# A change to a kernel

A Trainium2 kernel in raw Bass. Each change is traced through the code before it is run; then its result is given, and at the end why.

## The inputs

From the reference program:

~~~python
D_MODEL = 4096
BATCH = 1
SEQ = 256
DEPTH = 1
HEAD_DIM = 128
W_A = D_MODEL // 4
W_B = D_MODEL // 2
W_C = D_MODEL - W_A - W_B
D_MIX = W_A + W_B + W_C
H_A = W_A // HEAD_DIM
DQK_A = HEAD_DIM // 2
DV_A = HEAD_DIM
GATE_CAP = 15.0
H_B = W_B // HEAD_DIM
HKV_B = 4
Q_LORA = 896
IDX_H = 16
IDX_D = 64
TOPK = 256
QBLK = 128
H_C = W_C // HEAD_DIM
DK_C = HEAD_DIM
DV_C = HEAD_DIM
CONV_K = 4
CHUNK = 64
EPS = 1e-6
IN_SPLITS = (H_A * DQK_A, H_A * DQK_A, W_A, H_A, H_A, W_A, W_A,
             Q_LORA, HKV_B * HEAD_DIM, HKV_B * HEAD_DIM, IDX_D, IDX_H, W_B,
             3 * W_C, H_C, H_C, W_C)
N_IN = sum(IN_SPLITS)
kernel_name = "hymba_style_mlstm_dsa_gdn_hybrid"
_drawn_inputs = setup_inputs
def setup_inputs(seed: int = 0) -> dict:
    key = jax.random.key(seed)
    ks = jax.random.split(key, 18)
    f32 = jnp.float32
    L = DEPTH
    def nrm(k, shape, scale):
        return scale * jax.random.normal(k, shape, f32)
    x = jax.random.normal(ks[0], (BATCH, SEQ, D_MODEL), f32)
    norm_g = 1.0 + nrm(ks[1], (L, D_MODEL), 0.02)
    w_in = nrm(ks[2], (L, D_MODEL, N_IN), D_MODEL ** -0.5)
    w_out = nrm(ks[3], (L, D_MIX, D_MODEL), D_MIX ** -0.5)
    m_ib = nrm(ks[4], (L, H_A), 0.1)
    m_fb = 3.0 + nrm(ks[5], (L, H_A), 0.5)
    m_norm_g = 1.0 + nrm(ks[6], (L, W_A), 0.02)
    a_cq_g = 1.0 + nrm(ks[7], (L, Q_LORA), 0.02)
    a_wuq = nrm(ks[8], (L, Q_LORA, W_B), Q_LORA ** -0.5)
    a_wuqi = nrm(ks[9], (L, Q_LORA, IDX_H * IDX_D), Q_LORA ** -0.5)
    a_qn_g = 1.0 + nrm(ks[10], (L, HEAD_DIM), 0.02)
    a_kn_g = 1.0 + nrm(ks[11], (L, HEAD_DIM), 0.02)
    a_ki_g = 1.0 + nrm(ks[12], (L, IDX_D), 0.02)
    a_ki_b = nrm(ks[13], (L, IDX_D), 0.02)
    d_conv_w = nrm(ks[14], (L, CONV_K, 3 * W_C), CONV_K ** -0.5)
    d_a_log = jnp.log(jax.random.uniform(ks[15], (L, H_C), f32, 1.0, 16.0))
    dt = jnp.exp(jax.random.uniform(ks[16], (L, H_C), f32, math.log(1e-3), math.log(1e-1)))
    d_dt_bias = dt + jnp.log(-jnp.expm1(-dt))
    d_norm_g = 1.0 + nrm(ks[17], (L, DV_C), 0.02)
    return {"x": x, "norm_g": norm_g, "w_in": w_in, "w_out": w_out,
            "m_ib": m_ib, "m_fb": m_fb, "m_norm_g": m_norm_g,
            "a_cq_g": a_cq_g, "a_wuq": a_wuq, "a_wuqi": a_wuqi, "a_qn_g": a_qn_g,
            "a_kn_g": a_kn_g, "a_ki_g": a_ki_g, "a_ki_b": a_ki_b,
            "d_conv_w": d_conv_w, "d_a_log": d_a_log, "d_dt_bias": d_dt_bias, "d_norm_g": d_norm_g}
def setup_inputs(seed=0):
    import zlib
    import numpy as np
    out = dict(_drawn_inputs(seed))
    spreads = {}
    factors = {'norm_g': 3.459,
     'm_ib': 8.0,
     'm_norm_g': 8.0,
     'a_cq_g': 7.461,
     'a_qn_g': 8.0,
     'a_kn_g': 8.0,
     'a_ki_g': 7.654,
     'a_ki_b': 8.0,
     'd_norm_g': 8.0}
    for name, (base, spread) in spreads.items():
        noise = np.random.default_rng([zlib.crc32(name.encode()), seed]).standard_normal(out[name].shape)
        drawn = base * np.exp(spread * noise) if base else spread * noise
        out[name] = jnp.asarray(drawn.astype(out[name].dtype))
    for name, factor in factors.items():
        out[name] = (out[name] * factor).astype(out[name].dtype)
    return out
~~~

## The kernel

This version passes the check below. Parts that the changes do not touch are left out, as marked.

~~~python
from contextlib import ExitStack
import concourse.bass as bass
from concourse import mybir
F32 = mybir.dt.float32
F32R = mybir.dt.float32r
BF16 = mybir.dt.bfloat16
ALU = mybir.AluOpType
ACT = mybir.ActivationFunctionType
AX_X = mybir.AxisListType.X
P = 128
D = 4096
SEQ = 256
M = SEQ // P
KT = D // P
HEAD = 128
W_A, W_B, W_C = D // 4, D // 2, D // 4
H_A, H_B, H_C = W_A // HEAD, W_B // HEAD, W_C // HEAD
DQK = HEAD // 2
GATE_CAP = 15.0
HKV = 4
GRP = H_B // HKV
Q_LORA = 896
QKT = Q_LORA // P
IDX_H, IDX_D = 16, 64
TOPK = min(256, SEQ // 4)
CONV_K = 4
EPS = 1e-6
NEG = -1e30
# ... lines 29 to 31 left out
C_AV = C_AK + H_A * DQK
C_AI = C_AV + W_A
C_AO = C_AI + 2 * H_A
C_AZ = C_AO + W_A
C_BCQ = C_AZ + W_A
C_BK = C_BCQ + Q_LORA
C_BV = C_BK + HKV * HEAD
C_BKI = C_BV + HKV * HEAD
C_BZ = C_BKI + IDX_D + IDX_H
C_CQKV = C_BZ + W_B
C_CB = C_CQKV + 3 * W_C
C_CZ = C_CB + 2 * H_C
N_IN = C_CZ + W_C
G_AI, G_AF, G_CB, G_CA, G_KI, G_WI, G_W = 0, 8, 16, 24, 32, 96, 112
R_NORM, R_CQ, R_QN, R_KN, R_KIG, R_KIB, R_MN, R_DN, R_N = 0, 32, 39, 40, 41, 42, 43, 51, 52
N_TAP = CONV_K * 3 * W_C // P
CH = 3 * W_C // P
RAW_BUFS = 4
# ... lines 50 to 55 stand in the diff
UNITS = [(hg, m) for hg in range(H_C // 4) for m in range(M)]
USES = {"par": 2, "gt": 2, "gb": 1, "kx": 1, "conv": 1, "cn": 1, "ca": 2, "cg": 2, "ct": 1, "cm": 1, "cu": 1, "cv": 1,
        "ck": 1, "cs": 1, "cr": 1, "co": 2, "bt": 1, "bkt": 2, "bit": 2, "bsc": 2, "bqt": 2, "bs": 1, "bp": 1,
        "bo": 1, "at": 2, "ae": 2, "ap": 1, "yt": 1}
def plan():
    wide = 2
    blocks = []
    def block(kind, arg, operand, kts, per, width, matrix, col):
        blocks.append(dict(kind=kind, arg=arg, operand=operand, kts=kts, per=per, width=width, matrix=matrix,
                           col=col))
    full = list(range(KT))
    def project(kind, arg, col, width=512):
# ... lines 68 to 78 stand in the diff
        project("silu", W_A + 512 * j, C_BZ + 512 * j)
    for j in range(2):
# ... lines 81 to 93 left out
    chunks, last = [], []
    for b, blk in enumerate(blocks):
# ... lines 96 to 99 left out
    def end(kind, arg=0):
        return next(last[b] for b, x in enumerate(blocks) if x["kind"] == kind and x["arg"] == arg)
    def weave(at, pieces, every=1):
        for piece in pieces:
            woven[at] += [] if piece is None else piece if isinstance(piece, list) else [piece]
            at += every
        return at
    for b, x in enumerate(blocks):
        woven[last[b]].append(("evac", b))
# ... lines 109 to 121 stand in the diff
            at = weave(at, [("ct", (u, lv)), ("cm", (u, lv)), ("cu", (u, lv))])
        at = weave(at, [("cv", u), ("ck", u) if m == 0 else ("cs", u), ("cr", u), ("co", u), ("cy", u), None])
    at = max(at, end("bkv", 512) + 1)
    at = weave(at, [("bn", 0), None, ("bkn", 0), None, None] + [("bt", i) for i in range(4)] + [("bkt", 0)])
    assert at <= end("silu", W_A + 512 * 3) + 1, (at, end("silu", W_A + 512 * 3))
    at = weave(end("bi", 0) + 1, [("bit", 0)] + [("bsc", (0, p)) for p in range(4)])
    at = weave(max(at, end("bi", 1) + 1), [("bit", 1)] + [("bsc", (1, p)) for p in range(4)])
    for m in range(M):
        at = weave(at, [("btk", (m, i)) for i in range(0, TOPK // 8, 3 - m)] + [("bts", (m, 0)), ("bts", (m, 1))])
    assert at <= end("bq", 0) + 1, (at, end("bq", 0))
    for g in range(HKV):
        at = weave(end("bq", g) + 1, [("bqn", g), None, None, ("bqt", g)])
# ... lines 134 to 140 left out
    at = end("av", 1) + 2
    for h in range(H_A):
        at = weave(at, [("ae", h), None, None, ("ap", h), None, None, ("ay", h), None])
    at = weave(at + 1, [("yt", i) for i in range(4)], 2)
    assert at <= end("out1", 7), (at, end("out1", 7))
    use, order = 0, {}
    for slot in woven:
        for i, (name, arg) in enumerate(slot):
# ... lines 149 to 152 left out
def hybrid_kernel(nc, x, norm_g, w_in, w_out, m_ib, m_fb, m_norm_g, a_cq_g, a_wuq, a_wuqi, a_qn_g, a_kn_g,
                  a_ki_g, a_ki_b, d_conv_w, d_a_log, d_dt_bias, d_norm_g, out):
    blocks, chunks, last, woven, _ = plan()
# ... lines 156 to 162 left out
    x_dram = x[0].rearrange("(m p) d -> p m d", p=P)
    out_dram = out[0].rearrange("(m p) d -> p m d", p=P)
    with ExitStack() as ctx:
        def sb(name, shape, dt=F32, stack=ctx):
# ... lines 167 to 172 stand in the diff
        op_lo = sb("op_lo", [P, KT, SEQ], F32R)
# ... lines 174 to 190 stand in the diff
        hcol = sb("hcol", [8, 8])
        eps = sb("eps", [P, 1])
        ssq = sb("ssq", [P, M, NX // M])
# ... lines 194 to 204 stand in the diff
            [("cT", [P, CH, SEQ], F32)] + [(n, [P, 4, P], F32) for n in
             ("c_kb", "c_gam", "c_at", "c_bt", "c_u", "c_v", "c_kd")])
# ... lines 207 to 213 left out
        a_s, a_qT, a_kT, a_v, a_m, a_p, a_h, a_sq, acc0 = region(
            [("a_s", [P, M, 512], F32), ("a_qT", [P, 4, SEQ], F32), ("a_kT", [P, 4, SEQ], F32),
             ("a_v", [P, M, H_A, HEAD + 1], F32), ("a_m", [P, 3 * P], F32), ("a_p", [P, 3 * P], F32),
# ... lines 217 to 223 stand in the diff
        head_ready = sem("head_ready")
# ... lines 225 to 230 left out
        acc_ready = sem("acc_ready")
# ... lines 232 to 237 left out
        g_act = sem("g_act")
# ... lines 239 to 248 stand in the diff
        c_u0 = sem("c_u0")
# ... lines 250 to 262 left out
        a_y = sem("a_y")
# ... lines 264 to 270 stand in the diff
            k0, n = kts[0], len(kts)
            blk = blocks[b]
# ... lines 273 to 283 stand in the diff
            return tensor[:, c % SPLIT_BUFS, 0:len(kts) * blocks[b]["width"]]
        def bank(use):
            return mix[use % 4]
        def wait_filled(eng, use):
            eng.wait_ge(filled[use % 4], use // 4 + 1)
        def wait_emptied(eng, use):
            if use >= 4:
                eng.wait_ge(emptied[use % 4], use // 4)
# ... lines 292 to 295 left out
        use_of = {(name, arg): U0 + use for slot in woven for name, arg, use in slot}
        def wait_read(eng, name, arg, i=0):
            use = use_of[name, arg] + i
            eng.wait_ge(emptied[use % 4], use // 4 + 1)
        def wait_stored(eng, kind, arg=0):
            b = next(i for i, x_ in enumerate(blocks) if x_["kind"] == kind and x_["arg"] == arg)
            eng.wait_ge(acc_read[b % 2], b // 2 + 1)
        def conv_stage(j):
            return y[:, :, W_A + 512 * (j % 2):W_A + 512 * (j % 2) + 512]
        def c_square(i):
            return kv[:, 0, 512 * (i % 2):512 * (i % 2) + 512]
# ... lines 307 to 310 left out
        def out_acc(n):
            return acc0[:, :, 512 * n:512 * n + 512] if n < 2 else y[:, :, 512 * n:512 * n + 512]
        def y_gain(kt):
            if kt < W_A // P:
                return par[:, R_MN + kt:R_MN + kt + 1]
            return par[:, R_DN:R_DN + 1] if kt >= (W_A + W_B) // P else None
# ... lines 317 to 324 stand in the diff
                for dst, src in raw_dmas(c):
                    sp.dma_start(dst, src).then_inc(raw_ready[c % RAW_BUFS], 16)
            sp.dma_start(norm_in[0:32, :], norm_g[0].rearrange("(r p) -> r p", p=P)).then_inc(norm_in_ready, 16)
# ... lines 328 to 338 stand in the diff
            for r, a in ((R_KIG, a_ki_g), (R_KIB, a_ki_b)):
                for i in range(2):
                    sp.dma_start(par_in[r - R_CQ:r - R_CQ + 1, i * IDX_D:(i + 1) * IDX_D], a).then_inc(par_in_ready, 16)
            sp.dma_start(tap_in[0:N_TAP, :], d_conv_w[0].rearrange("t (c p) -> (t c) p", p=P)).then_inc(
# ... lines 343 to 350 stand in the diff
            steps = [0]
            def step(ins):
                steps[0] += 1
                ins.then_inc(pool_step, 1)
                pool.wait_ge(pool_step, steps[0])
            def select(view, op, fill, base, pattern, cm):
                step(nc.gpsimd.affine_select(out=view, in_=view, compare_op=op, fill=fill, base=base,
                                             pattern=pattern, channel_multiplier=cm))
# ... lines 359 to 371 stand in the diff
            select(low[:], ALU.is_ge, NEG, 0, [[-1, P]], 1)
# ... lines 373 to 382 left out
            nc.gpsimd.engine_nop().then_inc(const_ready, 1)
            wait_read(pool, "bo", (HKV - 1, 2))
            for n in range(D // 512):
                if 512 * n == W_A:
# ... lines 387 to 396 stand in the diff
                ins.then_inc(filled[use % 4], 1)
            def turn(dst, src, n=P):
                return nc.tensor.transpose(dst, src, ident[0:n, 0:n])
            def chunk(c):
                b, kts = chunks[c]
                blk = blocks[b]
# ... lines 403 to 405 left out
                pe.wait_ge(lo_ready, c + 1)
# ... lines 407 to 413 stand in the diff
                    if blk["operand"] == "cq":
# ... lines 415 to 427 stand in the diff
                else:
# ... lines 429 to 435 stand in the diff
                        wait_emptied(pe, u)
# ... lines 437 to 453 left out
            def conv(i, use):
                wait_stored(pe, "conv", i // 2)
                wait_emptied(pe, use)
                for j in range(2):
                    for m in range(M):
                        ins = turn(bank(use)[:, j * SEQ + m * P:j * SEQ + m * P + P],
# ... lines 460 to 480 stand in the diff
                        h = 4 * hg + a
# ... lines 482 to 484 left out
            def ct(arg, use):
# ... lines 486 to 488 left out
                else:
                    wait_read(pe, "cu", (u, lv - 1))
# ... lines 491 to 499 left out
            def cm(arg, use):
                u, lv = arg
                wait_read(pe, "ct", arg)
# ... lines 503 to 608 left out
            def ae(h, use):
                half = slice(64 * (h % 2), 64 * (h % 2) + 64)
                for i in range(2):
                    wait_read(pe, "at", 0, i)
                    wait_read(pe, "at", 1, i)
                for i in range(2):
# ... lines 615 to 623 stand in the diff
                        ins = nc.tensor.matmul(b[:, SEQ:3 * P], a_kT[half, h // 2, P:SEQ],
# ... lines 625 to 637 left out
            def yt(i, use):
                if i < 4:
                    pe.wait_ge(a_y, H_A)
# ... lines 641 to 656 left out
            pieces = dict(par=par_columns, gt=gt, gb=gb, kx=kx, conv=conv, cn=cn, ca=ca, cg=cg, ct=ct, cm=cm, cu=cu, cv=cv, ck=ck,
                          cs=cs, cr=cr, co=co, bt=bt, bkt=bkt, bit=bit, bsc=bsc, bqt=bqt, bs=bs, bp=bp, bo=bo,
# ... lines 659 to 665 stand in the diff
                        ins = turn(bank(use)[:, j * SEQ + m * P:j * SEQ + m * P + P],
                                   xs[:, m, (2 * i + j) * P:(2 * i + j) * P + P])
                end_fill(ins, use)
            pe.wait_ge(const_ready, 1)
# ... lines 670 to 673 left out
            for c in range(len(chunks)):
# ... lines 675 to 677 left out
                if c == NX:
                    pe.wait_ge(const_ready, 2)
# ... lines 680 to 683 left out
        def _(act):
            steps = [0]
            func = nc.scalar.activation
            def step(ins):
                steps[0] += 1
                ins.then_inc(act_step, 1)
                act.wait_ge(act_step, steps[0])
            def done_bank(ins, use):
                ins.then_inc(emptied[use % 4], 1)
            def split_hi(c):
                act.wait_ge(raw_ready[c % RAW_BUFS], raw_count(c))
                if c >= SPLIT_BUFS:
                    d = c - SPLIT_BUFS
                    b = chunks[d][0]
                    if d == last[b]:
                        act.wait_ge(acc_ready, b + 1)
# ... lines 700 to 702 left out
                func(split_ap(w_hi, c), w_raw[:, c % RAW_BUFS, 0:n], ACT.Copy).then_inc(hi_ready, 1)
            def evac(b, _):
# ... lines 705 to 709 left out
                act.wait_ge(acc_ready, b + 1)
                if kind in ("silu", "ao", "az"):
                    for m in range(M):
                        dst = acc[b % 2][m][:] if kind == "az" else y[:, m, arg:arg + 512]
                        ins = func(dst, acc[b % 2][m][:], ACT.Sigmoid if kind == "ao" else ACT.Silu,
                                   scale=rstd[:, m:m + 1])
                        if m == 0:
                            step(ins)
                    ins.then_inc(az_ready if kind == "az" else acc_read[b % 2], 1)
                    return
# ... lines 720 to 730 stand in the diff
                        dst = qs[:, m, :]
                    elif kind == "aqk":
                        dst = a_s[:, m, :]
                    else:
                        dst = a_v[:, m, 4 * arg:4 * arg + 4, 0:HEAD]
# ... lines 736 to 743 left out
            def gt(_, use):
# ... lines 745 to 747 left out
                func(rows[:, 0, :], b[0:8, 0:SEQ], ACT.Tanh, bias=hcol[:, 4:5], scale=1 / GATE_CAP).then_inc(g_act, 1)
# ... lines 749 to 752 left out
                func(rows[:, 1, :], rows[:, 1, :], ACT.Ln, bias=1.0).then_inc(g_act, 1)
                wait_filled(act, use + 1)
                b = bank(use + 1)
                func(rows[:, 3, :], b[0:8, 0:SEQ], ACT.Exp, scale=-1.0).then_inc(g_act, 1)
                done_bank(func(rows[:, 2, :], b[0:8, SEQ:2 * SEQ], ACT.Identity, bias=hcol[:, 3:4]), use + 1)
            def g2(_, use):
                act.wait_ge(g_dve, 1)
                step(func(rows[:, 4, :], rows[:, 4, :], ACT.Exp, scale=-1.0))
                func(rows[:, 4, :], rows[:, 4, :], ACT.Ln, bias=1.0).then_inc(g_act, 1)
            def g4(_, use):
                act.wait_ge(g_dve, 2)
                func(rows[:, 5, 0:P], rows[:, 2, 0:P], ACT.Exp, bias=rows[:, 2, P - 1:P], scale=-1.0).then_inc(
                    g_rows, 1)
                act.wait_ge(g_dve, 3)
                func(rows[:, 4, :], rows[:, 4, :], ACT.Exp).then_inc(g_rows, 1)
# ... lines 768 to 773 stand in the diff
                for j in range(2):
                    c = 2 * i + j
                    ins = func(cT[:, c, :], bank(use)[:, j * SEQ:j * SEQ + SEQ], ACT.Copy,
                               scale=par[:, R_N + 3 * CH + c:R_N + 3 * CH + c + 1])
                ins.then_inc(conv_y, 1)
                wait_read(act, "conv", i)
                t = cT[:, 2 * i:2 * i + 2, :].rearrange("p c t -> p (c t)")
# ... lines 781 to 788 stand in the diff
            def ce(i, use):
                wait_read(act, "cn", i)
                func(c_norm(i), c_norm(i), ACT.Exp, scale=-0.5).then_inc(c_r, 1)
            def ca(u, use):
                hg, m = UNITS[u]
                wait_read(act, "ca", u, 1)
# ... lines 795 to 820 left out
            def co(u, use):
# ... lines 822 to 826 left out
                else:
                    for a in range(4):
                        ins = func(c_kb[:, a, :], bank(use + 1)[:, a * P:a * P + P], ACT.Copy,
                                   scale=gder[:, 2 + m, 4 * hg + a:4 * hg + a + 1])
                    done_bank(ins, use + 1)
                wait_read(act, "co", u)
# ... lines 833 to 839 stand in the diff
                        step(ins)
# ... lines 841 to 848 left out
            def head_norms(n):
                for m in range(M):
                    src = kv[:, m, 0:512] if n == 0 else qs[:, m, :]
                    func(b_sq[:, m * 512:m * 512 + 512], src, ACT.Square).then_inc(b_sq_ready, 1)
# ... lines 853 to 900 left out
            def ae(h, use):
                wait_read(act, "ae", h)
                func(a_m[:, 0:SEQ], a_m[:, 0:SEQ], ACT.Exp, bias=gcol[:, 5, h:h + 1])
                func(a_m[:, SEQ:3 * P], a_m[:, SEQ:3 * P], ACT.Exp, bias=gcol[:, 6, h:h + 1]).then_inc(a_exp, 1)
# ... lines 905 to 911 left out
            def yt(i, use):
                wait_filled(act, use)
                for j in range(2):
                    kt = 2 * i + j
                    gain = y_gain(kt)
# ... lines 917 to 923 stand in the diff
                use = 1 + i
                wait_filled(act, use)
                for j in range(2):
                    kt = 2 * i + j
                    ins = func(op_hi[:, kt, :], bank(use)[:, j * SEQ:j * SEQ + SEQ], ACT.Copy,
                               scale=par[:, R_NORM + kt:R_NORM + kt + 1])
# ... lines 930 to 938 stand in the diff
                split_hi(c)
            for c in range(len(chunks)):
# ... lines 941 to 944 left out
                if c < NX - 1:
                    x_square(c)
                    if c == NX - 2:
# ... lines 948 to 951 left out
                        act.wait_ge(const_ready, 2)
# ... lines 953 to 956 left out
        def _(dve):
            steps = [0]
            vec = nc.vector
            def step(ins, but=0):
                steps[0] += 1
                ins.then_inc(dve_step, 1)
                dve.wait_ge(dve_step, steps[0] - but)
            def done_bank(ins, use):
                ins.then_inc(emptied[use % 4], 1)
            def split_lo(c):
                dve.wait_ge(hi_ready, c + 1)
                n = len(chunks[c][1]) * blocks[chunks[c][0]]["width"]
                vec.tensor_tensor(split_ap(w_lo, c), w_raw[:, c % RAW_BUFS, 0:n], split_ap(w_hi, c).bitcast(F32),
                                  ALU.subtract).then_inc(lo_ready, 1)
            def evac(b, _):
                blk = blocks[b]
                kind, arg = blk["kind"], blk["arg"]
                if kind == "out1":
                    dve.wait_ge(acc_ready, b + 1)
                    dve.wait_ge(x_again[arg], 16)
                    for m in range(M):
                        ins = vec.tensor_tensor(out_acc(arg)[:, m, :], acc[b % 2][m][:], out_acc(arg)[:, m, :],
                                                ALU.add)
# ... lines 980 to 985 stand in the diff
                        ins = vec.tensor_tensor(out_acc(arg)[:, m, :], acc[b % 2][m][:], out_acc(arg)[:, m, :],
# ... lines 987 to 1013 left out
            def g1(_, use):
# ... lines 1015 to 1017 left out
                wait_read(dve, "gt", 0, 1)
                vec.scalar_tensor_tensor(rows[:, 4, :], rows[:, 2, :], -1.0, rows[:, 2, :], ALU.mult,
                                         ALU.max).then_inc(g_dve, 1)
            def g3(_, use):
                dve.wait_ge(g_act, 4)
                step(vec.scalar_tensor_tensor(rows[:, 2, :], rows[:, 2, :], 0.0, rows[:, 4, :], ALU.max, ALU.add))
# ... lines 1024 to 1036 stand in the diff
                step(vec.tensor_tensor_scan(rows[:, 1, :], rows[:, 0, :], rows[:, 0, :], 0.0, ALU.max, ALU.max))
                step(vec.tensor_scalar(rows[:, 1, :], rows[:, 1, :], -1.0, None, ALU.mult))
                vec.tensor_tensor(rows[:, 4, :], rows[:, 4, :], rows[:, 1, :], ALU.add).then_inc(g_dve, 1)
            def gb(_, use):
                wait_filled(dve, use)
                done_bank(vec.tensor_copy(gcol[:].rearrange("p a b -> p (a b)"), bank(use)[:, 0:72]), use)
                dve.wait_ge(emptied[use % 4], use // 4 + 1)
                vec.tensor_scalar(gder[:, 0:2, :], gcol[:, 0:2, :], -1.0, None, ALU.mult).then_inc(g_cols, 1)
# ... lines 1045 to 1052 stand in the diff
                    step(vec.bn_stats(st[:, 32:38], small[:, m, G_KI:G_KI + IDX_D]))
                    step(vec.bn_aggr(st[:, 38:40], st[:, 32:38]))
                    step(vec.tensor_copy(st[:, 18 + m:19 + m], st[:, 38:39]))
                    step(vec.tensor_copy(st[:, 20 + m:21 + m], st[:, 39:40]))
            def kr(_, use):
# ... lines 1058 to 1069 left out
            def conv(i, use):
                dve.wait_ge(conv_y, i + 1)
                for d in range(1, CONV_K):
                    for j in range(2):
                        c = 2 * i + j
                        row = R_N + (CONV_K - 1 - d) * CH + c
                        ins = vec.scalar_tensor_tensor(cT[:, c, d:SEQ], bank(use)[:, j * SEQ:j * SEQ + SEQ - d],
                                                       par[:, row:row + 1], cT[:, c, d:SEQ], ALU.mult, ALU.add)
# ... lines 1078 to 1083 stand in the diff
                t = cT[:, 2 * i:2 * i + 2, :].rearrange("p c t -> p (c t)")
                if i < 4:
                    ins = vec.scalar_tensor_tensor(t, t, HEAD ** -0.5, g, ALU.mult, ALU.mult)
                else:
                    ins = vec.tensor_tensor(t, t, g, ALU.mult)
# ... lines 1089 to 1101 stand in the diff
                    wait_filled(dve, use + i)
                    done_bank(vec.tensor_tensor(dst[:], bank(use + i)[:].rearrange("p (a b) -> p a b", a=4), c_gam[:],
# ... lines 1104 to 1106 left out
                vec.tensor_tensor(c_u[:], ident[:].unsqueeze(1).to_broadcast([P, 4, P]), c_u[:],
                                  ALU.subtract).then_inc(c_u0, 1)
# ... lines 1109 to 1213 left out
            def bts(arg, use):
                m, part = arg
                cols = slice(0, P) if m == 0 else slice(P, 3 * P)
                w = P * (m + 1)
                work = b_s[:, 0:w]
# ... lines 1219 to 1225 stand in the diff
                    diag = sc[:, 2 * m * P:2 * m * P + P]
# ... lines 1227 to 1254 left out
            def at(j, use):
                if j == 0:
# ... lines 1257 to 1264 stand in the diff
            def ap(h, use):
# ... lines 1266 to 1298 left out
            def par_columns(_, use):
# ... lines 1300 to 1306 stand in the diff
                use = 1 + i
                dve.wait_ge(x_hi_ready, i + 1)
                for j in range(2):
                    kt = 2 * i + j
# ... lines 1311 to 1320 left out
            for c in range(len(chunks)):
# ... lines 1322 to 1325 left out
                if c == NX - 1:
                    dve.wait_ge(ss_ready, NX)
                    step(vec.tensor_reduce(rstd[:], ssq[:], AX_X, ALU.add))
                    rsqrt_mean(rstd[:], D, rstd_ready)
                    dve.wait_ge(const_ready, 2)
# ... lines 1331 to 1347 left out
    for i, (shape, dtype) in enumerate(_OUTS):
# ... lines 1349 to 1353 left out
~~~

## The check

Each version is built for the chip and then run in the instruction-level simulator with its race detector on. The run must end, and the outputs must be finite and agree with the reference within bounds. A version can fail by a data race, a semaphore race, a deadlock, NaN or inf, wrong values, a read of memory that it has not written, or a refusal by the build. The simulator fills memory that was never written with NaN and refuses most reads of bytes that still belong to an earlier tile.

## Change 1, to the kernel above

~~~diff
--- before.py
+++ after.py
@@ -50,6 +50,7 @@
 SPLIT_BUFS = 4
 AHEAD = SPLIT_BUFS - 1
 NX = KT // 2
+X_PARTS = [(0, SEQ), (SEQ, 512)] + [(q, q + 512) for q in range(512, D, 512)]
 RSQRT = 1597463007.0
 NEWTON = 3
 LEVELS = 7
@@ -68,11 +69,10 @@
         block(kind, arg, "h", full, wide, width, "w_in", col)
     for j in range(6):
         project("conv", j, C_CQKV + 512 * j)
-    block("gates", 0, "h", full, 8, G_W, "w_in", 0)
+    project("gates", 512, C_BCQ + 512, Q_LORA - 512 + G_W)
     for j in range(2):
         project("silu", W_A + W_B + 512 * j, C_CZ + 512 * j)
     project("cq", 0, C_BCQ)
-    project("cq", 512, C_BCQ + 512, Q_LORA - 512)
     project("bkv", 0, C_BK)
     project("bkv", 512, C_BV)
     for j in range(4):
@@ -109,13 +109,12 @@
     woven[NX - 1].append(("par", 0))
     for j in range(6):
         at = weave(end("conv", j) + 2, [("conv", 2 * j), ("conv", 2 * j + 1)], 6)
-    g = end("gates") + 2
-    weave(g, [("gt", 0), ("kn", 0), ("kr", 0), ("g1", 0), ("g2", 0), None, ("g3", 0), ("kd", 0), ("g4", 0), ("kx", 0),
-              ("gb", 0)])
-    at = weave(max(at, g + 4), [("csq", 0)])
-    for i in range(8):
-        at = weave(at, [([("csq", i + 1)] if i < 7 else []) + [("cn", i)]])
-    at = weave(at, [None] + [("ce", i) for i in range(8)])
+    g = end("gates", 512) + 2
+    g_end = weave(g, [("gt", 0), ("g1", 0), ("g2", 0), ("kn", 0), ("g3", 0), ("kr", 0), ("g4", 0), ("kd", 0), ("gb", 0),
+                      ("kx", 0), ("gs", 0)]) + 1
+    for i in range(9):
+        at = weave(at, [([("csq", i)] if i < 8 else []) + ([("cn", i - 1)] if i > 0 else [])])
+    at = max(weave(at, [None] + [("ce", i) for i in range(8)]), g_end)
     for u, (hg, m) in enumerate(UNITS):
         at = weave(at, [("ca", u), ("cg", u), None])
         for lv in range(1, LEVELS):
@@ -167,6 +166,9 @@
             return stack.enter_context(nc.sbuf_tensor(name, shape, dt))
         def sem(name):
             return ctx.enter_context(nc.semaphore(name))
+        def region(names):
+            with ExitStack() as stack:
+                return [sb(n, s, d, stack) for n, s, d in names]
         acc = [[ctx.enter_context(nc.psum_tensor(f"acc{b}{m}", [P, 512], F32)) for m in range(M)] for b in range(2)]
         mix = [ctx.enter_context(nc.psum_tensor(f"mix{b}", [P, 512], F32)) for b in range(4)]
         op_hi = sb("op_hi", [P, KT, SEQ], F32R)
@@ -174,17 +176,20 @@
         w_raw = sb("w_raw", [P, RAW_BUFS, 1024])
         w_hi = sb("w_hi", [P, SPLIT_BUFS, 1024], F32R)
         w_lo = sb("w_lo", [P, SPLIT_BUFS, 1024], F32R)
+        _, csq_hi, _, csq_lo = region([("y_0", [P, W_A + 1024], F32), ("csq_hi", [P, 2, 512], F32R),
+                                       ("y_1", [P, D - 1024], F32), ("csq_lo", [P, 2, 512], F32R)])
         y = sb("y", [P, M, D])
         kv = sb("kv", [P, M, 1024])
         ident = sb("ident", [P, P])
-        ones = sb("ones", [P, P])
-        sel = sb("sel", [8, 8, P])
+        ones = sb("ones", [P, P], F32R)
+        sel = sb("sel", [8, 8, P], F32R)
         level = sb("level", [P, LEVELS, P], BF16)
-        tri = sb("tri", [P, 3, P], BF16)
+        tri = sb("tri", [P, 2, P], BF16)
         cap = sb("cap", [P, P], BF16)
         low = sb("low", [P, P], BF16)
         par = sb("par", [P, R_N + N_TAP])
         small = sb("small", [P, M, G_W])
+        rows_r, = region([("rows_r", [8, 6, SEQ], F32R)])
         rows = sb("rows", [8, 6, SEQ])
         gcol = sb("gcol", [P, 9, 8])
         gder = sb("gder", [P, 6, 8])
@@ -194,11 +199,9 @@
         rstd = sb("rstd", [P, M])
         newton = sb("newton", [P, 8])
         newton2 = sb("newton2", [P, 8])
+        newton_act = sb("newton_act", [P, 1])
         st = sb("st", [P, 48])
         kiT = sb("kiT", [P, SEQ])
-        def region(names):
-            with ExitStack() as stack:
-                return [sb(n, s, d, stack) for n, s, d in names]
         xs, norm_in = region([("xs", [P, M, D], F32), ("norm_in", [P, P], F32)])
         _, par_in, tap_in = region([("xs_", [P, M, D + P], F32), ("par_in", [P, P], F32), ("tap_in", [P, P], F32)])
         cT, c_kb, c_gam, c_at, c_bt, c_u, c_v, c_kd = region(
@@ -217,7 +220,7 @@
              ("a_h", [P, M, P], F32), ("a_sq", [P, P], F32), ("acc0", [P, M, W_A], F32)])
         par_in_ready = sem("par_in_ready")
         norm_in_ready = sem("norm_in_ready")
-        x_ready = [sem(f"x_ready{q}") for q in range(8)]
+        x_ready = [sem(f"x_ready{q}") for q in range(len(X_PARTS))]
         raw_ready = [sem(f"raw_ready{b}") for b in range(RAW_BUFS)]
         const_ready = sem("const_ready")
         pool_step = sem("pool_step")
@@ -239,10 +242,13 @@
         g_dve = sem("g_dve")
         g_rows = sem("g_rows")
         g_cols = sem("g_cols")
+        g_hi = sem("g_hi")
+        g_split = sem("g_split")
         k_dup = sem("k_dup")
         conv_y = sem("conv_y")
         conv_ready = sem("conv_ready")
         c_sq = sem("c_sq")
+        c_sq_lo = sem("c_sq_lo")
         c_r = sem("c_r")
         c_nd = sem("c_nd")
         c_gam_ready = sem("c_gam_ready")
@@ -264,7 +270,10 @@
         a_ss = sem("a_ss")
         y_hi_ready = sem("y_hi_ready")
         x_again = [sem(f"x_again{n}") for n in range(D // 512)]
+        last_half = sem("last_half")
+        last_out = sem("last_out")
         out_done = sem("out_done")
+        last_done = sem("last_done")
         block = ctx.enter_context(nc.Block())
         def raw_dmas(c):
             b, kts = chunks[c]
@@ -273,11 +282,13 @@
             dst = w_raw[:, c % RAW_BUFS, 0:n * blk["width"]].rearrange("p (k n) -> p k n", k=n)
             src = matrix[blk["matrix"]][:, k0:k0 + n, :]
             if blk["kind"] == "gates":
+                g0 = blk["width"] - G_W
                 return [(dst[:, :, g:g + w], src[:, :, col:col + w]) for g, col, w in
-                        ((G_AI, C_AI, 16), (G_CB, C_CB, 16), (G_KI, C_BKI, IDX_D + IDX_H))]
+                        ((0, blk["col"], g0), (g0 + G_AI, C_AI, 2 * H_A), (g0 + G_CB, C_CB, 2 * H_C),
+                         (g0 + G_KI, C_BKI, IDX_D + IDX_H))]
             return [(dst, src[:, :, blk["col"]:blk["col"] + blk["width"]])]
         def raw_count(c):
-            return 16 * sum(3 if blocks[chunks[i][0]]["kind"] == "gates" else 1
+            return 16 * sum(4 if blocks[chunks[i][0]]["kind"] == "gates" else 1
                             for i in range(c % RAW_BUFS, c + 1, RAW_BUFS))
         def split_ap(tensor, c):
             b, kts = chunks[c]
@@ -317,8 +328,8 @@
         @block.sync
         def _(sp):
             def x_piece(q):
-                sp.dma_start(xs[:, :, 512 * q:512 * q + 512], x_dram[:, :, 512 * q:512 * q + 512]).then_inc(
-                    x_ready[q], 16)
+                a, z = X_PARTS[q]
+                sp.dma_start(xs[:, :, a:z], x_dram[:, :, a:z]).then_inc(x_ready[q], 16)
             def weights(c):
                 if c >= RAW_BUFS:
                     sp.wait_ge(lo_ready, c - RAW_BUFS + 1)
@@ -328,11 +339,10 @@
             x_piece(0)
             weights(0)
             x_piece(1)
-            weights(1)
-            for q in range(2, 8):
-                x_piece(q)
-                if q < RAW_BUFS:
-                    weights(q)
+            for c in range(1, NX - 2):
+                weights(c)
+                if c % 2 == 1:
+                    x_piece((c + 3) // 2)
             for r, a in ((R_CQ, a_cq_g[0].rearrange("(r p) -> r p", p=P)), (R_QN, a_qn_g), (R_KN, a_kn_g),
                          (R_MN, m_norm_g[0].rearrange("(r p) -> r p", p=P)), (R_DN, d_norm_g)):
                 sp.dma_start(par_in[r - R_CQ:r - R_CQ + a.shape[0], :], a).then_inc(par_in_ready, 16)
@@ -343,8 +353,13 @@
                 par_in_ready, 16)
             for i, a in enumerate((m_ib, m_fb, d_a_log, d_dt_bias)):
                 sp.dma_start(hcol[:, i:i + 1], a.rearrange("o h -> h o")).then_inc(par_in_ready, 16)
-            for c in range(RAW_BUFS, len(chunks)):
+            for c in range(NX - 2, len(chunks)):
                 weights(c)
+            for m in range(M):
+                sp.wait_ge(last_out, m + 1)
+                n = D - 512
+                sp.dma_start(out_dram[:, m, n:D], out_acc(n // 512)[:, m, :]).then_inc(last_done, 16)
+            sp.wait_ge(last_done, 16 * M)
         PAR_DMAS = 16 * 14
         @block.gpsimd
         def _(pool):
@@ -359,13 +374,12 @@
             step(nc.gpsimd.memset(ident[:], 0.0))
             select(ident[:], ALU.not_equal, 1.0, 0, [[-1, P]], 1)
             nc.gpsimd.engine_nop().then_inc(const_ready, 1)
-            step(nc.gpsimd.memset(ones[:], 1.0))
+            step(nc.gpsimd.memset(ones[:].bitcast(F32), 1.0))
             step(nc.gpsimd.memset(eps[:], EPS))
-            step(nc.gpsimd.memset(sel[:], 0.0))
+            step(nc.gpsimd.memset(sel[:].bitcast(F32), 0.0))
             select(sel[:], ALU.not_equal, 1.0, 0, [[-1, 8], [0, P]], 1)
             step(nc.gpsimd.memset(tri[:], 0.0))
-            for i in (0, 2):
-                select(tri[:, i, :], ALU.is_ge, NEG, 0, [[1, P]], -1)
+            select(tri[:, 0, :], ALU.is_ge, NEG, 0, [[1, P]], -1)
             step(nc.gpsimd.memset(cap[:], BIG))
             select(cap[:], ALU.is_ge, -BIG, 0, [[-1, P]], 1)
             step(nc.gpsimd.memset(low[:], 0.0))
@@ -387,10 +401,10 @@
                     for i in range(12, 16):
                         wait_read(pool, "yt", i)
                 pool.dma_start(out_acc(n), x_dram[:, :, 512 * n:512 * n + 512]).then_inc(x_again[n], 16)
-            for n in range(D // 512):
+            for n in range(D // 512 - 1):
                 wait_stored(pool, "out2", n)
                 pool.dma_start(out_dram[:, :, 512 * n:512 * n + 512], out_acc(n)).then_inc(out_done, 16)
-            pool.wait_ge(out_done, 16 * (D // 512))
+            pool.wait_ge(out_done, 16 * (D // 512 - 1))
         @block.tensor
         def _(pe):
             def end_fill(ins, use):
@@ -407,7 +421,11 @@
                 hi, lo = {"h": (op_hi, op_lo), "cq": (cq_hi, cq_lo), "y": (op_hi, op_lo)}[blk["operand"]]
                 hv = split_ap(w_hi, c).rearrange("p (k n) -> p k n", k=len(kts))
                 lv = split_ap(w_lo, c).rearrange("p (k n) -> p k n", k=len(kts))
-                for i, kt in enumerate(kts):
+                if c == len(chunks) - 1:
+                    order = [(i, kt, [m]) for m in range(M) for i, kt in enumerate(kts)]
+                else:
+                    order = [(i, kt, range(M)) for i, kt in enumerate(kts)]
+                for i, kt, ms in order:
                     if b == 0:
                         use = 1 + kt // 2
                         pe.wait_ge(emptied[use % 4], use // 4 + 1)
@@ -415,13 +433,15 @@
                         wait_read(pe, "bt", kt // 2)
                     if blk["kind"] in ("out1", "out2") and blk["arg"] == 0:
                         wait_read(pe, "yt", kt // 2)
-                    for m in range(M):
+                    for m in ms:
                         o = acc[b % 2][m][:, 0:w]
                         tok = slice(m * P, m * P + P)
                         nc.tensor.matmul(o, hi[:, kt, tok], hv[:, i, :], start=(kt == blk["kts"][0]), stop=False)
                         nc.tensor.matmul(o, hi[:, kt, tok], lv[:, i, :], start=False, stop=False)
                         last_mm = nc.tensor.matmul(o, lo[:, kt, tok], hv[:, i, :], start=False,
                                                    stop=(kt == blk["kts"][-1]))
+                        if c == len(chunks) - 1 and m == 0 and kt == kts[-1]:
+                            last_mm.then_inc(last_half, 1)
                 if c == last[b]:
                     last_mm.then_inc(acc_ready, 1)
                     pe_done[0] += 1
@@ -429,7 +449,7 @@
                     last_mm.then_inc(split_used, 1)
             pe_done = [0]
             def gt(_, use):
-                wait_stored(pe, "gates")
+                wait_stored(pe, "gates", 512)
                 for i in range(4):
                     u = use + i // 2
                     if i % 2 == 0:
@@ -460,21 +480,29 @@
                                    conv_stage(i // 2)[:, m, (i % 2) * SEQ + j * P:(i % 2) * SEQ + j * P + P])
                 end_fill(ins, use)
             def cn(i, use):
-                pe.wait_ge(c_sq, i + 1)
-                wait_emptied(pe, use)
-                end_fill(nc.tensor.matmul(bank(use)[:], ones[:], c_square(i), start=True, stop=True), use)
+                pe.wait_ge(c_sq_lo, i + 1)
+                wait_emptied(pe, use)
+                nc.tensor.matmul(bank(use)[:], ones[:], csq_hi[:, i % 2, :], start=True, stop=False)
+                end_fill(nc.tensor.matmul(bank(use)[:], ones[:], csq_lo[:, i % 2, :], start=False, stop=True), use)
+            def spread(o, h, hi, lo):
+                nc.tensor.matmul(o, sel[:, h, :], hi, start=True, stop=False)
+                return nc.tensor.matmul(o, sel[:, h, :], lo, start=False, stop=True)
             def ca(u, use):
                 hg, m = UNITS[u]
-                for i, r in enumerate((3, 2)):
-                    wait_emptied(pe, use + i)
-                    for a in range(4):
-                        ins = nc.tensor.matmul(bank(use + i)[:, a * P:a * P + P], sel[:, 4 * hg + a, :],
-                                               rows[:, r, m * P:m * P + P], start=True, stop=True)
-                    end_fill(ins, use + i)
+                pe.wait_ge(g_split, 1)
+                for a in range(4):
+                    i = a // 2
+                    if a % 2 == 0:
+                        wait_emptied(pe, use + i)
+                    ins = spread(bank(use + i)[:, (a % 2) * SEQ:(a % 2) * SEQ + SEQ], 4 * hg + a,
+                                 rows_r[:, 4:6, m * P:m * P + P], rows_r[:, 2:4, m * P:m * P + P])
+                    if a % 2:
+                        end_fill(ins, use + i)
             def cg(u, use):
                 hg, m = UNITS[u]
                 tok = slice(m * P, m * P + P)
-                wait_read(pe, "ca", u)
+                for i in range(2):
+                    wait_read(pe, "ca", u, i)
                 for i in range(2):
                     wait_emptied(pe, use + i)
                     for a in range(4):
@@ -615,9 +643,7 @@
                     wait_emptied(pe, use + i)
                     b = bank(use + i)
                     if i == 0:
-                        nc.tensor.matmul(b[:, 0:SEQ], sel[:, h, :], rows[:, 1, :], start=True, stop=True)
-                        ins = nc.tensor.matmul(b[:, SEQ:3 * P], sel[:, h, :], rows[:, 1, P:SEQ], start=True,
-                                               stop=True)
+                        ins = spread(b[:, 0:SEQ], h, rows_r[:, 0, :], rows_r[:, 1, :])
                     else:
                         nc.tensor.matmul(b[:, 0:SEQ], a_kT[half, h // 2, 0:P], a_qT[half, h // 2, :], start=True,
                                          stop=True)
@@ -659,7 +685,7 @@
                           at=at, ae=ae, ap=ap, yt=yt)
             def x_columns(i):
                 use = 1 + i
-                pe.wait_ge(x_ready[i // 2], 16)
+                pe.wait_ge(x_ready[i if i < 2 else i // 2 + 1], 16)
                 wait_emptied(pe, use)
                 for j in range(2):
                     for m in range(M):
@@ -720,11 +746,12 @@
                 for m in range(M):
                     src = acc[b % 2][m][:, 0:w]
                     if kind == "gates":
-                        dst = small[:, m, :]
+                        func(small[:, m, :], src[:, w - G_W:w], ACT.Copy, scale=rstd[:, m:m + 1])
+                        dst, src = y[:, m, arg:arg + w - G_W], src[:, 0:w - G_W]
                     elif kind == "conv":
                         dst = conv_stage(arg)[:, m, :]
                     elif kind == "cq":
-                        dst = y[:, m, arg:arg + w]
+                        dst = y[:, m, 0:w]
                     elif kind == "bkv":
                         dst = kv[:, m, arg:arg + w]
                     elif kind in ("bi", "bq"):
@@ -768,6 +795,10 @@
             def gb(_, use):
                 act.wait_ge(g_cols, 1)
                 func(gder[:, 2:4, :], gcol[:, 0:2, :], ACT.Exp).then_inc(g_cols, 1)
+            def gs(_, use):
+                wait_filled(act, use_of["gb", 0])
+                func(rows_r[:, 0, :], rows[:, 1, :], ACT.Copy)
+                func(rows_r[:, 4:6, :], rows[:, 2:4, :], ACT.Copy).then_inc(g_hi, 1)
             def conv(i, use):
                 wait_read(act, "par", 0, 1)
                 wait_filled(act, use)
@@ -781,8 +812,12 @@
                 func(t, t, ACT.Silu).then_inc(conv_ready, 1)
             def csq(i, use):
                 act.wait_ge(conv_ready, 12)
-                func(c_square(i), cT[:, 2 * i:2 * i + 2, :].rearrange("p c t -> p (c t)"), ACT.Square).then_inc(
-                    c_sq, 1)
+                if i >= 2:
+                    act.wait_ge(c_sq_lo, i - 1)
+                step(func(c_square(i), cT[:, 2 * i:2 * i + 2, :].rearrange("p c t -> p (c t)"), ACT.Square))
+                if i >= 2:
+                    wait_filled(act, use_of["cn", i - 2])
+                func(csq_hi[:, i % 2, :], c_square(i), ACT.Copy).then_inc(c_sq, 1)
             def cn(i, use):
                 wait_filled(act, use)
                 done_bank(func(c_norm(i), bank(use)[:], ACT.Ln, bias=eps[:]), use)
@@ -833,7 +868,8 @@
                 func(c_gam[:].rearrange("p a b -> p (a b)"), c_at[:].rearrange("p a b -> p (a b)"),
                      ACT.Square).then_inc(c_osq, 1)
             def bn(_, use):
-                wait_stored(act, "cq", 512)
+                wait_stored(act, "cq")
+                wait_stored(act, "gates", 512)
                 for m in range(M):
                     ins = func(b_sq[:, 0:Q_LORA], y[:, m, 0:Q_LORA], ACT.Square, accum_out=st[:, 4 + m:5 + m])
                     if m == 0:
@@ -917,7 +953,7 @@
                     ins = func(op_hi[:, kt, :], bank(use)[:, j * SEQ:j * SEQ + SEQ], ACT.Copy,
                                scale=1.0 if gain is None else gain)
                 ins.then_inc(y_hi_ready, 1)
-            pieces = dict(evac=evac, gt=gt, g2=g2, g4=g4, gb=gb, conv=conv, csq=csq, cn=cn, ce=ce, ca=ca, ct=ct, cv=cv,
+            pieces = dict(evac=evac, gt=gt, g2=g2, g4=g4, gb=gb, gs=gs, conv=conv, csq=csq, cn=cn, ce=ce, ca=ca, ct=ct, cv=cv,
                           ck=ck, cr=cr, co=co, bn=bn, bt=bt, bkn=bkn, bqn=bqn, bkt=bkt, bit=bit, bsc=bsc, bqt=bqt,
                           bs=bs, bp=bp, at=at, ae=ae, ap=ap, yt=yt)
             def x_hi(i):
@@ -930,9 +966,12 @@
                 ins.then_inc(x_hi_ready, 1)
             def x_square(i):
                 q, m = i // M, i % M
-                act.wait_ge(x_ready[q], 16)
+                for part in ((0, 1) if q == 0 else (q + 1,)):
+                    act.wait_ge(x_ready[part], 16)
                 func(y[:, m, 512 * q:512 * q + 512], xs[:, m, 512 * q:512 * q + 512], ACT.Square,
                      accum_out=ssq[:, m, q:q + 1]).then_inc(ss_ready, 1)
+            act.wait_ge(const_ready, 1)
+            func(newton_act[:], ident[:, 0:1], ACT.Copy)
             act.wait_ge(emptied[0], 1)
             for c in range(AHEAD):
                 x_hi(c)
@@ -980,6 +1019,11 @@
                         if m == 0:
                             step(ins)
                     ins.then_inc(acc_read[b % 2], 1)
+                elif kind == "out2" and b == len(blocks) - 1:
+                    for m in range(M):
+                        dve.wait_ge(*((last_half, 1) if m == 0 else (acc_ready, b + 1)))
+                        vec.tensor_tensor(out_acc(arg)[:, m, :], acc[b % 2][m][:], out_acc(arg)[:, m, :],
+                                          ALU.add).then_inc(last_out, 1)
                 elif kind == "out2":
                     dve.wait_ge(acc_ready, b + 1)
                     for m in range(M):
@@ -1024,13 +1068,13 @@
                 step(vec.tensor_scalar(rows[:, 4, :], rows[:, 2, :], hcol[:, 6:7], -1.0, ALU.mult, ALU.mult))
                 for m in range(M):
                     tok = slice(m * P, m * P + P)
-                    ins = vec.tensor_tensor_scan(rows[:, 2, tok], ones[0:8, :], rows[:, 4, tok], 0.0, ALU.mult,
+                    ins = vec.tensor_tensor_scan(rows[:, 2, tok], ones[0:8, :].bitcast(F32), rows[:, 4, tok], 0.0, ALU.mult,
                                                  ALU.add)
                     if m == 0:
                         step(ins)
                 ins.then_inc(g_dve, 1)
                 dve.wait_ge(g_dve, 2)
-                step(vec.tensor_tensor_scan(rows[:, 4, :], ones[0:8, 0:1].to_broadcast([8, SEQ]), rows[:, 1, :], 0.0,
+                step(vec.tensor_tensor_scan(rows[:, 4, :], ones[0:8, 0:1].bitcast(F32).to_broadcast([8, SEQ]), rows[:, 1, :], 0.0,
                                             ALU.mult, ALU.add))
                 step(vec.scalar_tensor_tensor(rows[:, 0, :], rows[:, 0, :], GATE_CAP, rows[:, 4, :], ALU.mult,
                                               ALU.add))
@@ -1045,8 +1089,13 @@
                 dve.wait_ge(g_cols, 2)
                 vec.scalar_tensor_tensor(gder[:, 4:6, :], gcol[:, 2:4, :], -1.0, gder[:, 2:4, :], ALU.mult,
                                          ALU.mult).then_inc(g_cols, 1)
+            def gs(_, use):
+                dve.wait_ge(g_hi, 1)
+                vec.tensor_tensor(rows_r[:, 1, :], rows[:, 1, :], rows_r[:, 0, :].bitcast(F32), ALU.subtract)
+                vec.tensor_tensor(rows_r[:, 2:4, :], rows[:, 2:4, :], rows_r[:, 4:6, :].bitcast(F32),
+                                  ALU.subtract).then_inc(g_split, 1)
             def kn(_, use):
-                wait_stored(dve, "gates")
+                wait_stored(dve, "gates", 512)
                 for m in range(M):
                     step(vec.tensor_scalar(small[:, m, G_WI:G_WI + IDX_H], small[:, m, G_WI:G_WI + IDX_H],
                                            IDX_H ** -0.5 * IDX_D ** -0.5, None, ALU.mult))
@@ -1078,6 +1127,10 @@
                         if (d, j) != (CONV_K - 1, 1):
                             step(ins, but=1)
                 done_bank(ins, use)
+            def csq(i, use):
+                dve.wait_ge(c_sq, i + 1)
+                vec.tensor_tensor(csq_lo[:, i % 2, :], c_square(i), csq_hi[:, i % 2, :].bitcast(F32),
+                                  ALU.subtract).then_inc(c_sq_lo, 1)
             def ce(i, use):
                 dve.wait_ge(c_r, i + 1)
                 g = c_norm(i)
@@ -1089,13 +1142,15 @@
                 ins.then_inc(c_nd, 1)
             def ca(u, use):
                 hg, m = UNITS[u]
-                wait_filled(dve, use)
                 dve.wait_ge(c_nd, 8)
-                done_bank(vec.tensor_tensor(c_kb[:], bank(use)[:].rearrange("p (a b) -> p a b", a=4),
-                                            cT[:, 8 + 4 * hg:12 + 4 * hg, m * P:m * P + P], ALU.mult), use)
-                wait_filled(dve, use + 1)
-                done_bank(vec.tensor_tensor(c_gam[:], bank(use + 1)[:].rearrange("p (a b) -> p a b", a=4),
-                                            tri[:, 0:1, :].to_broadcast([P, 4, P]), ALU.add), use + 1)
+                for i in range(2):
+                    wait_filled(dve, use + i)
+                    pair = slice(2 * i, 2 * i + 2)
+                    b = bank(use + i)[:].rearrange("p (a r s) -> p a r s", a=2, r=2)
+                    k = 8 + 4 * hg + 2 * i
+                    vec.tensor_tensor(c_kb[:, pair, :], b[:, :, 1, :], cT[:, k:k + 2, m * P:m * P + P], ALU.mult)
+                    done_bank(vec.tensor_tensor(c_gam[:, pair, :], b[:, :, 0, :],
+                                                tri[:, 0:1, :].to_broadcast([P, 2, P]), ALU.add), use + i)
             def cg(u, use):
                 dve.wait_ge(c_gam_ready, u + 1)
                 for i, dst in enumerate((c_at, c_bt)):
@@ -1219,7 +1274,7 @@
                 gt_, eq = b_p[:, 0:w], b_p[:, 256:256 + w]
                 thr = top8[:, 7:8]
                 if part == 1:
-                    step(vec.tensor_tensor_scan(work, ones[:, 0:1].to_broadcast([P, w]), eq, 0.0, ALU.mult, ALU.add))
+                    step(vec.tensor_tensor_scan(work, ones[:, 0:1].bitcast(F32).to_broadcast([P, w]), eq, 0.0, ALU.mult, ALU.add))
                     step(vec.scalar_tensor_tensor(work, work, st[:, 40:41], eq, ALU.is_le, ALU.mult))
                     step(vec.tensor_tensor(work, work, gt_, ALU.add))
                     step(vec.tensor_scalar(sc[:, cols], work, 1.0, -NEG, ALU.subtract, ALU.mult))
@@ -1257,8 +1312,8 @@
                     vec.memset(a_v[:, :, :, HEAD:HEAD + 1], 1.0).then_inc(a_one, 1)
             def ae(h, use):
                 wait_filled(dve, use)
-                done_bank(vec.tensor_tensor(a_m[:], bank(use)[:, 0:3 * P], tri[:].rearrange("p a b -> p (a b)"),
-                                            ALU.add), use)
+                vec.tensor_tensor(a_m[:, 0:SEQ], bank(use)[:, 0:SEQ], tri[:].rearrange("p a b -> p (a b)"), ALU.add)
+                done_bank(vec.tensor_tensor(a_m[:, SEQ:3 * P], bank(use)[:, P:SEQ], tri[:, 0, :], ALU.add), use)
                 dve.wait_ge(a_exp, h + 1)
                 wait_filled(dve, use + 1)
                 done_bank(vec.tensor_tensor(a_p[:], bank(use + 1)[:, 0:3 * P], a_m[:], ALU.mult), use + 1)
@@ -1300,7 +1355,7 @@
                 for i, (c0, n) in enumerate(((R_CQ, R_N - R_CQ), (R_N, N_TAP))):
                     wait_filled(dve, use + i)
                     done_bank(vec.tensor_copy(par[:, c0:c0 + n], bank(use + i)[:, 0:n]), use + i)
-            pieces = dict(par=par_columns, evac=evac, g1=g1, g3=g3, gb=gb, kn=kn, kr=kr, kd=kd, kx=kx, conv=conv, ce=ce, ca=ca, cg=cg, cm=cm, cu=cu, cs=cs,
+            pieces = dict(par=par_columns, evac=evac, g1=g1, g3=g3, gb=gb, gs=gs, kn=kn, kr=kr, kd=kd, kx=kx, conv=conv, csq=csq, ce=ce, ca=ca, cg=cg, cm=cm, cu=cu, cs=cs,
                           co=co, cy=cy, bn=bn, bt=bt, bkn=bkn, bqn=bqn, bsc=bsc, btk=btk, bts=bts, bs=bs, bo=bo, at=at, ae=ae, ap=ap, ay=ay,
                           yt=yt)
             def x_lo(i):
~~~

### Trace

1. Hunks in order.
 - X_PARTS: nine x column ranges.
 - plan: "gates" becomes arg 512, width 384+112=496; block ("cq",512) goes; csq/cn/ce and g pieces are rewoven, "gs" added.
 - Buffers: `csq_hi`/`csq_lo` alias `y`; `rows_r` aliases `rows`; `ones`, `sel` become F32R; `tri` has 2 planes; `newton_act` is added; `region` moves up.
 - Semaphores: nine `x_ready`; `g_hi`, `g_split`, `c_sq_lo`, `last_half`, `last_out`, `last_done`.
 - raw_dmas/raw_count: 4 DMAs per gates chunk.
 - SP: x pieces interleaved with weights; SP stores the last output block.
 - Pool: bitcast memsets, one tri select, 7 output stores.
 - PE: last chunk ordered by m; cn, ca, ae take hi/lo pairs.
 - ACT: gates evac in two parts, gs, csq split, bn waits, x_square parts, early Copy.
 - DVE: last out2 evac per m, bitcasts, gs, csq, ca by pairs, ae in two parts.

2. X parts. The list has 2+7=9 entries. SP issues parts 0 and 1, then for c=1,3,...,13 part (c+3)//2 = 2,3,...,8: every part once. Tile pair i covers columns 256i to 256i+255; `x_ready[i if i < 2 else i // 2 + 1]` gives i=0→0, 1→1, 2→2 (512:1024), 15→8 (3584:4096). `x_square` with q=0 waits for both halves, with q≥1 for part q+1. These match.

3. Can the interleaving deadlock? `weights(c)` waits for lo_ready ≥ c-3. Part q follows weights(2q-3), so it needs split_lo(2q-7), while its first user is tile pair 2q-2. For part 8: split_lo(9) must finish before tile pair 14 is needed. `split_hi(9)` needs raw 9 and the release of chunk 5. The printed ACT start-up prepares AHEAD=3 chunks, so chunk 5 needs nothing near pair 14. x_square(c) needs part c//2+1, so x_square first needs part 8 at c=14. The small parameter DMAs now follow weights(13), which needs lo_ready 10; `woven[NX - 1].append(("par", 0))` uses them at chunk 15. Weights 14 and 15 follow without gap (`range(NX - 2, ...)`). No cycle among the printed lines.

4. Gates chunk. g0=384; pieces land at 0:384, 384:400, 400:416, 416:496: all 496 columns. Two k tiles take 992 of 1024 elements. raw_count charges 4×16. Evac writes small from `src[:, w - G_W:w]` = 384:496 and y[:, m, 512:896] from 0:384; cq writes 0:512. Both carry rstd. `bn` waits for both blocks before reading `y[:, m, 0:Q_LORA]`. The acc_read increment sits on a later ACT instruction than the small write, so kn and gt wait for both.

5. Is y[:, :, 512:896] touched between gates evac and bn? conv_stage covers 1024:2048; the C silu blocks 3072:4096. `c_norm` is in left-out lines, so its place cannot be set against this range. No printed line collides.

6. Schedule, with E = end of conv 5. conv leaves at=E+14. Gates ends at E+16, g=E+18, gs at g+10=E+28, g_end=E+30. csq/cn take 9 slots to E+23, ce reaches E+32; ca starts at max(32,30)=E+32, after gs. Four units of 3+18+6=27 slots end at E+140; the bn group adds 11: E+151. The bound is end of B silu 3 plus 1: 16+32+16+32+64+1 = E+161. The assert holds.

7. csq aliases. y_0 is 2048 elements, so csq_hi is y[:,0,2048:3072]; y_1 of 3072 puts csq_lo at 6144:7168 = y[:,1,2048:3072]. The total of 7168 elements fits inside y's 8192. Earlier writes there are ACT's x_square; the next are the B silu evacs after bkv, behind acc_ready of matmuls PE issues after every cn. kv[:,0] is rewritten by bkv 0 at about E+80, also after cn. Does anything run past slot E+23 on these bytes? Only cn and csq read them, so no.

8. csq hand-off. i=0: ACT squares, `step`s, copies to hi, c_sq=1; DVE forms lo, c_sq_lo=1; PE cn(0) waits for 1. i=2: ACT waits c_sq_lo≥1, so DVE has read square slot 0 and hi slot 0; then waits cn(0) filled before rewriting hi[0]. DVE csq(2) waits c_sq≥3, which follows that fill, so lo[0] is free too. i=7 waits c_sq_lo≥6 and cn(5). cn(i-2) sits in slot i-1, before csq(i) in slot i: no cycle.

9. gs. rows_r is allocated, released, then rows of the same shape takes its place. ACT waits for gb's fill, by which time PE has read its rows, then writes hi of row 1 to row 0 and hi of rows 2:4 to rows 4:6. DVE waits g_hi and rewrites rows 1 and 2:4 in place with the same element positions. Are old values wanted later? The printed later readers, ca and ae, use rows_r; gb's columns are in gcol. g_split rides on DVE's second subtraction.
   Chain: g1→g2 (g_dve 1), g3 (g_act 4), g4 (g_dve 2, 3), gb, gs: slots g+1, +2, +4, +6, +8, +10, in dependency order.

10. ca. `spread` multiplies by sel[:, h, :] a [8,2,128] moving operand: 256 columns, row 2 then row 3; lo likewise from 2:4. Heads a=0,1 go to halves of bank use, a=2,3 to use+1. The second head's start=True clears the bank's bits (the Trainium skill's PSUM page: bits, not data), but the first head's hi and lo are already summed, so nothing is lost. DVE takes r=1 (beta) times k and r=0 plus tri: the old pairing. c_kb now needs both banks; cg waits for both, and ACT ca waits for the second, which follows the first in DVE order.
    c_gam's first pair is written after fill of use rather than use+1. The PE fill still follows PE's earlier unit work, and the printed last ACT write of c_gam is signalled by c_osq. This closes on printed lines.

11. ae and tri. Plane 0 is causal, plane 1 stays zero. Old planes were causal, 0, causal; the new code adds planes 0,1 to columns 0:256 and plane 0 to bank columns 128:256 for the third block. The dropped matmul produced those same columns. done_bank is on the later read.

12. Legality. `sel` is zeroed through an F32 view and then written by affine_select as F32R; `ones` is written only through the F32 view and read as F32R by cn. 1.0 is exact, so values are safe. The Trainium skill does not say whether an F32-written operand may feed an fp32r matmul; nor does any printed line settle the flat output against the two-dimension moving view. These stay open. Left-out users of ones or sel cannot be judged. GpSimd touches only SBUF here.

13. Last block. In the last chunk order is m=0 for both k tiles, then m=1. last_half is incremented on m=0's final matmul; m=1's final matmul carries acc_ready. DVE reads acc[.][0] while PE writes acc[.][1]: separate `[P, 512]` F32 tensors, one 2 KiB bank each, so no bank collision. last_out reaches 1 then 2; SP stores each half of columns 3584:4096 and waits 32 on last_done. Pool stores n=0..6 and waits 16×7. The missing acc_read increment had its only printed waiter in the removed n=7 trip.

14. Early ACT Copy reads ident after const_ready≥1, which follows its final select; newton_act is never read. SBUF growth is negative or trivial (tri loses 256 bytes per partition).

15. Weighing: no printed access fails. The riskiest new access is the reuse of csq_hi/csq_lo, closed by `wait_filled(act, use_of["cn", i - 2])` and `act.wait_ge(c_sq_lo, i - 1)`. Remaining risk lies in the F32-written ones under an F32R read and in the unseen c_norm range. The forecast is a pass.

Verdict before the run: it passes the check (chance of passing: 70 in 100).

### Result

The version passed the check.

## Why change 1 passed

A near version was refused by the build:

~~~text
AssertionError: memset: ap has dtype dt.float32r, which MEMSET cannot write (the compiler back end fails NEFF generation with NCC_IXCG864, an ISA check); memset a float32 bitcast of the access pattern instead, ap.bitcast(dt.float32), which fills it with the constant's float32 bits (a float32r matmul truncates the low 12 mantissa bits of whatever the tile holds)
  line 1404, in kernel: hybrid_kernel(nc, *args)
  line 362, in hybrid_kernel: @block.gpsimd
  line 375, in _: step(nc.gpsimd.memset(ones[:], 1.0))
~~~

From that version to this one:

~~~diff
--- before.py
+++ after.py
@@ -274,4 +274,5 @@
         last_out = sem("last_out")
         out_done = sem("out_done")
+        last_done = sem("last_done")
         block = ctx.enter_context(nc.Block())
         def raw_dmas(c):
@@ -358,5 +359,6 @@
                 sp.wait_ge(last_out, m + 1)
                 n = D - 512
-                sp.dma_start(out_dram[:, m, n:D], out_acc(n // 512)[:, m, :]).then_inc(out_done, 16)
+                sp.dma_start(out_dram[:, m, n:D], out_acc(n // 512)[:, m, :]).then_inc(last_done, 16)
+            sp.wait_ge(last_done, 16 * M)
         PAR_DMAS = 16 * 14
         @block.gpsimd
@@ -373,7 +375,7 @@
             select(ident[:], ALU.not_equal, 1.0, 0, [[-1, P]], 1)
             nc.gpsimd.engine_nop().then_inc(const_ready, 1)
-            step(nc.gpsimd.memset(ones[:], 1.0))
+            step(nc.gpsimd.memset(ones[:].bitcast(F32), 1.0))
             step(nc.gpsimd.memset(eps[:], EPS))
-            step(nc.gpsimd.memset(sel[:], 0.0))
+            step(nc.gpsimd.memset(sel[:].bitcast(F32), 0.0))
             select(sel[:], ALU.not_equal, 1.0, 0, [[-1, 8], [0, P]], 1)
             step(nc.gpsimd.memset(tri[:], 0.0))
@@ -403,5 +405,5 @@
                 wait_stored(pool, "out2", n)
                 pool.dma_start(out_dram[:, :, 512 * n:512 * n + 512], out_acc(n)).then_inc(out_done, 16)
-            pool.wait_ge(out_done, 16 * (D // 512 + 1))
+            pool.wait_ge(out_done, 16 * (D // 512 - 1))
         @block.tensor
         def _(pe):
~~~

The change turns `ones` and `sel` into F32R tiles, so that `cn` and `spread` can use them as fp32r matmul operands. The place where this most easily breaks is their initialisation on GpSimd. The near version kept `step(nc.gpsimd.memset(ones[:], 1.0))`, and the build refused it: the message says MEMSET cannot write an access pattern of dtype float32r and names the remedy, a float32 bitcast. This version writes `memset(ones[:].bitcast(F32), 1.0)` and `memset(sel[:].bitcast(F32), 0.0)`. The bytes are those of 1.0 and 0.0, whose low 12 mantissa bits are zero, so the truncation the message describes loses nothing.

The deciding rule comes from the message. The message stops at `ones`; that `sel` would be refused likewise is likely, not run. The `select` on `sel[:]` keeps the F32R view and the build accepts it.

The near version also differs in its completion counts: its SP stores incremented `out_done`, which Pool's stores share, and Pool waited for all of them. Here SP has `last_done` and waits `16 * M`, while Pool waits for its own seven stores. The refusal came first, so what those lines would have done is not run.

On a chip. No chip run of this version is shown, and a pass in the simulator leaves that open.

The trace in hindsight. The forecast was right. Step 12 decided it: it names the F32 views of the memsets, though not the rule that MEMSET may not write float32r. Its two open doubts, an operand filled by a memset through an F32 view under an fp32r matmul, as `ones` and `sel` are here, and the flat output against a two-dimension moving view, are settled for this build and simulator by the pass. Step 13 reviews the `last_done` and seven-store counts correctly. Steps 5 and 12 left `c_norm` and other readers of `ones` and `sel` to left-out lines; step 3 leaned partly on them too. Step 6 miscounts the bn group: five entries, four `bt` and one `bkt` make 10, so it ends at E+150, not E+151, and the assert against E+161 holds all the same.

To carry over. When a tile's dtype becomes float32r to feed matmuls, check every instruction that writes it: a memset cannot write the float32r access pattern itself (a float32 bitcast, as here, is accepted), and its constant must survive the loss of the low 12 mantissa bits.
